# A change to a kernel

A Trainium2 kernel in raw Bass. Each change is traced through the code before it is run; then its result is given, and at the end why.

## The inputs

From the reference program:

~~~python
D_MODEL = 1024
BATCH = 1
SEQ = 128
DEPTH = 1
DEC_BATCH = 1
DEC_SEQ = 1024
PAST_LEN = 128
GRID_W = 64
CONV_WIDTH = 1024
HGRN_HEADS = 8
HGRN_DK = 128
HGRN_DV = 128
HGRN_KW = HGRN_HEADS * HGRN_DK
HGRN_VW = HGRN_HEADS * HGRN_DV
CHUNK = 32
N_EXPERTS = 16
EC_CAPACITY_FACTOR = 2
D_EXPERT = 1024
EPS = 1e-6
PROJ_WIDTHS = (CONV_WIDTH, CONV_WIDTH, CONV_WIDTH, HGRN_KW, HGRN_KW, HGRN_KW,
               HGRN_VW, HGRN_VW, D_MODEL, D_MODEL)
PROJ_TOTAL = sum(PROJ_WIDTHS)
kernel_name = "hybrid_diffusion_conv_hgrn2_ec_moe_step"
_drawn_inputs = setup_inputs
def setup_inputs(seed: int = 0) -> dict:
    key = jax.random.key(seed)
    ks = jax.random.split(key, 24)
    n = jax.random.normal
    D = D_MODEL
    return {
        'x_prompt': n(ks[0], (BATCH, SEQ, D), jnp.float32),
        'x_sample': n(ks[1], (DEC_BATCH, DEC_SEQ, D), jnp.float32),
        'state_hgrn': 0.5 * n(ks[2], (DEC_BATCH, DEPTH, 2, HGRN_HEADS, HGRN_DK, HGRN_DV), jnp.float32),
        'c': n(ks[3], (DEC_BATCH, D), jnp.float32),
        'c_ctx': n(ks[4], (D,), jnp.float32),
        'w_ada': 0.5 * D ** -0.5 * n(ks[5], (DEPTH, D, 6 * D), jnp.float32),
        'b_ada': 0.02 * n(ks[6], (DEPTH, 6 * D), jnp.float32),
        'norm1': 1.0 + 0.05 * n(ks[7], (DEPTH, D), jnp.float32),
        'w_in': D ** -0.5 * n(ks[8], (DEPTH, D, PROJ_TOTAL), jnp.float32),
        'conv_w': 0.5 * n(ks[9], (DEPTH, 3, CONV_WIDTH), jnp.float32),
        'conv_b': 0.02 * n(ks[10], (DEPTH, CONV_WIDTH), jnp.float32),
        'hgrn_lb': 0.1 * n(ks[11], (2, DEPTH + 1, HGRN_KW), jnp.float32),
        'hgrn_onorm': 1.0 + 0.05 * n(ks[12], (DEPTH, HGRN_VW), jnp.float32),
        'w_out_a': CONV_WIDTH ** -0.5 * n(ks[13], (DEPTH, CONV_WIDTH, D), jnp.float32),
        'w_out_b': HGRN_VW ** -0.5 * n(ks[14], (DEPTH, HGRN_VW, D), jnp.float32),
        'w_o': D ** -0.5 * n(ks[15], (DEPTH, D, D), jnp.float32),
        'norm2': 1.0 + 0.05 * n(ks[16], (DEPTH, D), jnp.float32),
        'w_router': D ** -0.5 * n(ks[17], (DEPTH, D, N_EXPERTS), jnp.float32),
        'w_e_gate': D ** -0.5 * n(ks[18], (DEPTH, N_EXPERTS, D, D_EXPERT), jnp.float32),
        'w_e_up': D ** -0.5 * n(ks[19], (DEPTH, N_EXPERTS, D, D_EXPERT), jnp.float32),
        'w_e_down': D_EXPERT ** -0.5 * n(ks[20], (DEPTH, N_EXPERTS, D_EXPERT, D), jnp.float32),
        'final_norm': 1.0 + 0.05 * n(ks[21], (D,), jnp.float32),
    }
def setup_inputs(seed=0):
    import zlib
    import numpy as np
    out = dict(_drawn_inputs(seed))
    spreads = {}
    factors = {'state_hgrn': 8.0, 'conv_b': 8.0, 'hgrn_onorm': 8.0, 'norm2': 5.164}
    for name, (base, spread) in spreads.items():
        noise = np.random.default_rng([zlib.crc32(name.encode()), seed]).standard_normal(out[name].shape)
        drawn = base * np.exp(spread * noise) if base else spread * noise
        out[name] = __import__('jax').numpy.asarray(drawn.astype(out[name].dtype))
    for name, factor in factors.items():
        out[name] = (out[name] * factor).astype(out[name].dtype)
    return out
~~~

## The kernel

This version passes the check below. Parts that the changes do not touch are left out, as marked.

~~~python
from contextlib import ExitStack
import numpy as np
import concourse.bass as bass
from concourse import mybir
from concourse.alu_op_type import AluOpType as ALU
ACT = mybir.ActivationFunctionType
AX = mybir.AxisListType
F32 = mybir.dt.float32
F32R = mybir.dt.float32r
U32 = mybir.dt.uint32
BF16 = mybir.dt.bfloat16
ds = bass.ds
P = 128
D = 1024
KT = D // P
TL = 8
TN = TL + 1
CTX = TL
T = TN * P
NCH = 3
CH = T // NCH
# ... lines 22 to 24 left out
NE = 16
CAP_L = 2 * TL * P // NE
# ... lines 27 to 33 left out
C_TOK = C_IOTA + P
C_END = C_TOK + 2 * TN
C_GRP = C_END + P + 1
NCOL = 11
def shape_constants():
# ... lines 39 to 47 left out
    c[:, C_END:C_END + P] = np.where(t % 32 < CAP_C, t % 32 + 1, -1)
    c[:, C_END + P] = np.where(np.arange(P) % 32 < CAP_C, np.arange(P) // 32, 4 * T + np.arange(P) // 32 * CAP_C + np.arange(P) % CAP_C)
# ... lines 50 to 63 left out
def trunk(nc, x_prompt, x_sample, state, cond, c_ctx, w_ada, b_ada, norm1, w_in, conv_w, conv_b,
          hgrn_lb, onorm, w_out_a, w_out_b, w_o, norm2, w_router, w_eg, w_eu, w_ed, final_norm,
          consts, y_prompt, y_sample, new_state, upto="all"):
    ctx = ExitStack()
    with ctx:
# ... lines 69 to 71 left out
        def sem(name):
            stage_sems.append(nc.alloc_semaphore(name))
            return stage_sems[-1]
# ... lines 75 to 87 left out
        PS = [ctx.enter_context(nc.psum_tensor(f"bank{i}", [P, 512], F32)) for i in range(8)]
# ... lines 89 to 91 left out
        CST = keep("CST", [P, C_END])
# ... lines 93 to 107 left out
        def settled(eng):
            eng.sem_inc(passed["pool" if eng is nc.gpsimd else "sp"], 1)
# ... lines 110 to 176 left out
        def chunk_parts(n):
            lo_, hi_ = n * CH, (n + 1) * CH
            cuts = [(lo_, min(hi_, TL * P), 1)]
# ... lines 180 to 182 left out
        def opening_sync(sp):
            sp.dma_start(CR[0:1, :], c_ctx.rearrange("(a n) -> a n", a=1)).then_inc(cond_in, 16)
            sp.dma_start(CR[1:2, :], cond).then_inc(cond_in, 16)
            sp.dma_start(CST[:], consts[:, 0:C_END]).then_inc(const_in, 16)
# ... lines 187 to 205 left out
        def opening_act(act):
# ... lines 207 to 241 left out
            for n in range(NCH):
                cols = slice(n * CH, (n + 1) * CH)
                for k in range(4, KT):
                    for lo_, hi_, c in chunk_parts(n):
                        h = HT_FULL[:, 1, k, lo_:hi_]
# ... lines 247 to 298 left out
        def opening_vector(dve):
# ... lines 300 to 311 left out
            nc.vector.tensor_tensor(LBS[:], LBI[:, 0, :], LBI[:, 1, :], ALU.add).then_inc(lb_step, 1)
# ... lines 313 to 317 left out
            nc.vector.tensor_scalar(LBO[:, 1, :], LBO[:, 0, :], -1.0, 1.0, ALU.mult, ALU.add) \
# ... lines 319 to 341 left out
            nc.vector.tensor_tensor(MODX[:].rearrange("p b i -> p (b i)"), PS[1][:],
                                    BIX[:].rearrange("p b i -> p (b i)"), ALU.add).then_inc(mod_fix, 1)
            dve.wait_ge(mod_fix, 1)
            nc.vector.scalar_tensor_tensor(MODX[:, 2:4], MODX[:, 2:4], 1.0, NIX[:],
                                           ALU.add, ALU.mult).then_inc(mod_fix, 1)
            dve.wait_ge(mod_t, 1)
            for dst, lo_ in ((SH1T, 0), (A1T, 256)):
                ins = nc.vector.tensor_copy(dst[:], PS[3][:, lo_:lo_ + 256].rearrange("p (k r) -> p k r", r=32)[:, :, 0:2])
# ... lines 350 to 355 left out
            for n in range(NCH):
                cols = slice(n * CH, (n + 1) * CH)
                for k in range(4):
                    for lo_, hi_, c in chunk_parts(n):
                        h = HT_FULL[:, 1, k, lo_:hi_]
                        ins = nc.vector.tensor_scalar(h, h, A1T[:, k, c:c + 1], SH1T[:, k, c:c + 1],
                                                      ALU.mult, ALU.add)
# ... lines 363 to 415 left out
        STEPS = F_STEPS + A_STEPS + G_STEPS
# ... lines 417 to 504 left out
        def release(eng, g, j):
            kind = STEPS[j][0]
            kinds = {"f": "fw", "w": "fw", "q": "qo", "o": "qo", "g": "gh", "h": "gh"}.get(kind, kind)
            before = sum(1 for s in STEPS[:j + 1] if s[0] in kinds)
            s, per = {"fw": (z_read, 6), "v": (v_read, 3), "qo": (qo_read, 6), "x": (x_read, 3), "c": (cg_read, 3),
                      "b": (bg_read, 3), "gh": (gate_read, 6)}[kinds]
            eng.wait_ge(s, g * per + before + (per if kinds == "gh" else 0))
# ... lines 512 to 541 left out
        with nc.Block() as block:
# ... lines 543 to 604 left out
            def _(pe):
# ... lines 606 to 655 left out
                def score(g, t):
                    m, base = t // 2, t % 2 * P
# ... lines 658 to 662 left out
                    def block_of(out, of, level_k, level_q, ks, qs, size):
                        return nc.tensor.matmul(out[ks:ks + size, qs:qs + size],
                                                of[:, level_k, base + ks:base + ks + size],
                                                of[:, level_q, base + qs:base + qs + size], start=True, stop=True)
# ... lines 667 to 906 left out
            def _(dve):
# ... lines 908 to 912 left out
                def key_z(g, i):
                    d, n = i // NCH, i % NCH
                    dve.wait_ge(z_sig, g * 6 + i + 1)
                    nc.vector.tensor_scalar(KK[:, d, n * CH:(n + 1) * CH], ZS[:, i % 2], CWP[:, 9 + d:10 + d],
                                            CWP[:, 7 + d:8 + d], ALU.mult, ALU.add).then_inc(k_made, 1)
                def sums(g, i):
# ... lines 919 to 921 left out
                    nc.vector.tensor_tensor_scan(x, RM[:], x, 0.0, ALU.mult, ALU.add).then_inc(scanned, 1)
# ... lines 923 to 944 left out
                def update(g, i):
# ... lines 946 to 957 left out
                    for d in range(2):
                        here = tile_of(s, d)
                        there = here + (1 if d == 0 else -1)
                        ins = nc.vector.scalar_tensor_tensor(
                            SS[:, d, there, :], SS[:, d, here, :], DEC[:, d, here:here + 1],
                            src[:, d * P:(d + 1) * P], ALU.mult, ALU.add)
# ... lines 964 to 991 left out
                def mask(g, t):
# ... lines 993 to 1001 left out
                    nc.vector.tensor_tensor(SM[:, t % 2], SM2[:, 0], SM2[:, 1], ALU.add).then_inc(masked, 1)
# ... lines 1003 to 1016 left out
                def conv_dve(g, j):
# ... lines 1018 to 1024 left out
                    if kind == "b":
                        cuts = [(0, CH, ROW)] if i < NCH - 1 else [(0, CH - P, ROW), (CH - P, CH, P)]
                        dve.wait_ge(tap1, g * 3 + i + 1)
                        for lo_, hi_, row in cuts:
                            cv = c[:, lo_:hi_].rearrange("p (r w) -> p r w", w=row)
                            uv = u[:, lo_:hi_].rearrange("p (r w) -> p r w", w=row)
                            ins = nc.vector.scalar_tensor_tensor(cv[:, :, 1:], uv[:, :, :row - 1], tap[0],
                                                                 cv[:, :, 1:], ALU.mult, ALU.add)
                        ins.then_inc(conv_left, 1)
                        dve.wait_ge(conv_left, g * 3 + i + 1)
                        for lo_, hi_, row in cuts:
                            cv = c[:, lo_:hi_].rearrange("p (r w) -> p r w", w=row)
                            uv = u[:, lo_:hi_].rearrange("p (r w) -> p r w", w=row)
                            ins = nc.vector.scalar_tensor_tensor(cv[:, :, :row - 1], uv[:, :, 1:], tap[2],
                                                                 cv[:, :, :row - 1], ALU.mult, ALU.add)
# ... lines 1040 to 1173 left out
        MP = mg("MP", [P, 2, CH])
# ... lines 1175 to 1197 left out
        with nc.Block() as block:
# ... lines 1199 to 1303 left out
            def _(dve):
# ... lines 1305 to 1313 left out
                def gate(s, p, m, n):
# ... lines 1315 to 1323 left out
                    else:
                        part = MP[:, j % 2]
                        nc.vector.tensor_tensor(part, PS[j % 4][:, 0:CH], GL[:, j % 4], ALU.mult) \
                          .then_inc(sg_used, 1)
                        dve.wait_ge(sg_used, step + 5)
                        nc.vector.tensor_tensor(out, out, part.unsqueeze(1), ALU.add).then_inc(m_sum, 1)
# ... lines 1330 to 1333 left out
                def mod_rows(b):
# ... lines 1335 to 1337 left out
                    nc.vector.tensor_tensor(BI[0:98, b], PS[4 + b % 2][0:98, 0:64], BI[0:98, b],
                                            ALU.add).then_inc(am_row, 1)
                    if b == 11:
                        dve.wait_ge(am_row, 12)
                        nc.vector.scalar_tensor_tensor(BI[0:98, 8:12], BI[0:98, 8:12], 1.0, NI[0:98],
                                                       ALU.add, ALU.mult).then_inc(am_fix, 1)
# ... lines 1344 to 1364 left out
                            if n == 0:
                                mod_rows(KT + 4 * s + m)
        next_stage()
# ... lines 1368 to 1379 stand in the diff
        WOH = nc.alloc_sbuf_tensor_at("WOH", [P, 4, KT, GW], F32R, offset=W_OFF + 4 * SLOT)
        WOL = nc.alloc_sbuf_tensor_at("WOL", [P, 4, KT, GW], F32R, offset=WED_OFF)
        MIXL = nc.alloc_sbuf_tensor_at("MIXL", [P, KT, T], F32R, offset=hi - KT * T * 4)
        after_w = WED_OFF + 4 * SLOT
        mx = Region(nc, after_w, hi - KT * T * 4)
        G1 = mx("G1", [P, 2, D])
        SH2 = mx("SH2", [P, 2, D])
        A2 = mx("A2", [P, 2, D])
        XL = mx("XL", [P, 2, D])
        X1 = mx("X1", [P, 2, D])
        H2 = mx("H2", [P, 2, D])
        MH_FULL = nc.alloc_sbuf_tensor_at("MH_FULL", [P, 2, D], F32, offset=mx.at)
        MH = mx("MH", [P, 2, KT, P], F32R)
        RS2 = mx("RS2", [P, 2, TN])
        SMX = mx("SMX", [P, 3, TN])
        LEX = mx("LEX", [P, 2, NE])
        GRP = mx("GRP", [P, 3, P])
        sl = Region(nc, hi - KT * T * 4, hi)
        AFG = sl("AFG", [P, P])
        ABOVE = sl("ABOVE", [P, P])
        EQUAL = sl("EQUAL", [P, P])
# ... lines 1401 to 1407 stand in the diff
        modv_in = sem("modv_in")
        wr_in = sem("wr_in")
        spare_in = sem("spare_in")
# ... lines 1411 to 1415 left out
        mix_mm = sem("mix_mm")
# ... lines 1417 to 1433 left out
        aft_made = sem("aft_made")
        topk = sem("topk")
        ta_init = sem("ta_init")
        ta_part = sem("ta_part")
        pos_made = sem("pos_made")
# ... lines 1439 to 1444 stand in the diff
        thr_all = sem("thr_all")
        counted = sem("counted")
        tallied = sem("tallied")
# ... lines 1448 to 1450 left out
        with nc.Block() as block:
            @block.sync
            def _(sp):
                for i, dst in enumerate((G1, SH2, A2)):
                    for c in range(2):
# ... lines 1456 to 1461 stand in the diff
                    sp.dma_start(XL[:, i % 2], x_rows[t]).then_inc(xl_in[i % 2], 16)
                sp.dma_start(x1_d[T:T + CAP_C, :], x_prompt[0, 0:CAP_C, :]).then_inc(spare_in, 16)
                sp.dma_start(h2_d[T:T + CAP_C, :], x_prompt[0, 0:CAP_C, :]).then_inc(spare_in, 16)
                for q in range(4):
                    expert_rows(sp, q)
                sp.wait_ge(mix_mm, 2 * TN)
# ... lines 1468 to 1473 stand in the diff
                nc.gpsimd.memset(POST[:], 0.0).then_inc(ta_init, 1)
                nc.gpsimd.memset(HALF1[:], -1.0)
                nc.gpsimd.memset(HALF2[:], -1.0).then_inc(lists_set, 1)
# ... lines 1477 to 1480 left out
                for i, t in enumerate(ORDER):
# ... lines 1482 to 1484 left out
                    nc.gpsimd.tensor_tensor(X1[:, i % 2], X1[:, i % 2], XL[:, i % 2], ALU.add) \
# ... lines 1486 to 1489 left out
                    nc.gpsimd.tensor_tensor(H2[:, i % 2], H2[:, i % 2], SH2[:, c], ALU.add).then_inc(h2_made, 1)
# ... lines 1491 to 1506 left out
            def _(pe):
                def mix_part(i, h, first, last):
                    t = ORDER[i]
                    for n in range(first, last):
                        j, k = n // KT, n % KT
                        a, b = PARTS[j]
                        if i == 0 and a == 1 and k == 0:
                            pe.wait_ge(wo_lo, 2 * h + 2)
                        if h == 0 and b == 1 and k == 0:
                            pe.wait_ge(mix_lo, i + 1)
                        lhs = MIXL[:, k, t * P:(t + 1) * P] if b else MH[:, i % 2, k, :]
                        ins = nc.tensor.matmul(PS[2 * (i % 2) + h][:], lhs,
                                               (WOH, WOL)[a][:, 2 * h:2 * h + 2, k, :],
                                               start=(n == 0), stop=(n == 3 * KT - 1))
                    if last == 3 * KT:
                        ins.then_inc(mix_mm, 1)
                def mix_ready(i, h):
                    if h == 0:
                        pe.wait_ge(mix_hi, i + 1)
                    if i == 0:
                        pe.wait_ge(wo_hi, 2 * h + 2)
                    if i >= 2:
                        pe.wait_ge(x1_g, 2 * (i - 2) + h + 1)
                def mix_half(i, h):
                    mix_ready(i, h)
                    mix_part(i, h, 0, 3 * KT)
                def rows_t(i):
                    pe.wait_ge(h2_made, i + 1)
                    if i:
                        pe.wait_ge(h2_sb, 2 * i)
                    for h in range(2):
                        for k in range(4 * h, 4 * h + 4):
                            ins = nc.tensor.transpose(PS[4 + h][:, (k % 4) * P:(k % 4 + 1) * P],
                                                      H2[:, i % 2, k * P:(k + 1) * P], IDENT)
                        ins.then_inc(h2_t, 1)
                def router(i):
                    pe.wait_ge(h2_sb, 2 * i + 2)
# ... lines 1544 to 1549 stand in the diff
                                               stop=(k == KT - 1))
                    ins.then_inc(logits, 1)
                def affinity_t(i):
                    t = ORDER[i]
                    pe.wait_ge(aff_made, i + 1)
                    if i:
                        pe.wait_ge(aft_made, i)
                    nc.tensor.transpose(PS[7][0:NE, 0:P], TA[:, t, 0:NE], IDENT).then_inc(aff_t, 1)
                for i in range(TL):
                    mix_half(i, 0)
                    if i >= 2:
                        router(i - 2)
                    mix_half(i, 1)
                    if i >= 1:
                        rows_t(i - 1)
                    if i >= 2:
# ... lines 1566 to 1579 stand in the diff
                router(TL)
                affinity_t(TL)
                pe.wait_ge(grp_in, 16)
# ... lines 1583 to 1594 stand in the diff
                nc.tensor.transpose(PS[0][:, 0:NE], CUMC[:], IDENT[0:NE, 0:NE]).then_inc(pos_t, 1)
            @block.scalar
            def _(act):
                def mix_high(i):
# ... lines 1599 to 1645 left out
            def _(dve):
# ... lines 1647 to 1652 left out
                def residual(i, h):
# ... lines 1654 to 1656 left out
                    dve.wait_ge(mix_mm, 2 * i + h + 1)
# ... lines 1658 to 1671 left out
                def softmax_max(i):
                    dve.wait_ge(logits, i + 1)
                    nc.vector.tensor_reduce(SMX[:, 0, i:i + 1], PS[6][:, 0:NE], AX.X, ALU.max,
                                            negate=True).then_inc(lg_max, 1)
                def softmax_end(i):
                    dve.wait_ge(lg_exp, i + 1)
                    nc.vector.reciprocal(SMX[:, 2, i:i + 1], SMX[:, 1, i:i + 1]).then_inc(lg_rec, 1)
                    dve.wait_ge(lg_rec, i + 1)
                    if i == 0:
                        dve.wait_ge(ta_init, 3)
                    nc.vector.tensor_scalar(TA[:, ORDER[i], 0:NE], LEX[:, i % 2], SMX[:, 2, i:i + 1], None,
                                            ALU.mult).then_inc(aff_made, 1)
                def affinity_rows(i):
                    if i == 0:
                        dve.wait_ge(lists_set, 1)
                    dve.wait_ge(aff_t, i + 1)
                    nc.vector.tensor_copy(LIST_OF[i], PS[7][0:NE, 0:P]).then_inc(aft_made, 1)
                n = [0]
                def chained(ins):
# ... lines 1691 to 1699 stand in the diff
                        chained(nc.vector.max(best, lists))
                        chained(nc.vector.match_replace(lists, best, lists, -1.0))
# ... lines 1702 to 1709 stand in the diff
                                            ALU.subtract).then_inc(wo_lo, 1)
                    if slot == 1:
                        mix_low(0)
                mix_low(1)
                for i in range(TL):
                    residual(i, 0)
# ... lines 1716 to 1753 stand in the diff
                best_of_both(TOP2, TOP1[0:NE, :])
                nc.vector.tensor_reduce(THR[:], TOP1[0:NE, :], AX.X, ALU.min).then_inc(thr_made, 1)
                chained(nc.vector.tensor_scalar(SELC[:], HALF2[64:64 + NE, 0:P], 0.0, None, ALU.is_lt))
                dve.wait_ge(thr_all, 1)
                for i, (out, op) in enumerate(((ABOVE, ALU.is_gt), (EQUAL, ALU.is_equal))):
                    chained(nc.vector.tensor_scalar(out[:], AFG[:], PS[3][:, 0:1], None, op))
                    nc.vector.tensor_tensor_scan(COUNT[:, i], out[:], out[:], 0.0, ALU.add, ALU.max) \
                      .then_inc(counted, 1)
                chained(nc.vector.tensor_tensor_scan(CUMC[:], SELC[:], SELC[:], 0.0, ALU.add, ALU.max))
# ... lines 1763 to 1773 stand in the diff
                nc.vector.scalar_tensor_tensor(PLACE[:], PLACE[:], base, ABOVE[:], ALU.subtract, ALU.mult) \
                  .then_inc(place_made, 1)
                dve.wait_ge(pos_t, 1)
                nc.vector.tensor_copy(POST[:, CTX, 0:NE], PS[0][:, 0:NE])
                dve.wait_ge(place_t, 1)
                nc.vector.tensor_copy(POST[:, 0:TL, 0:NE], PS[2][:, P:2 * P].rearrange("p (t e) -> p t e", t=TL)) \
                  .then_inc(post_made, 1)
        if upto == "mixing":
            return
# ... lines 1783 to 1789 stand in the diff
        IDX = ex("IDX", [P, 3, NE], U32)
        TW = ex("TW", [P, 2, NE])
        TOK4 = ex("TOK4", [P, 1])
        XG = ex("XG", [P, D])
        XC = ex("XC", [P, GW])
        XFC_OFF = ex.at + NE % 2 * KT * CAP_L * 4
        XH = ex("XH", [P, 2, KT, CAP_L], F32R)
        XL2 = ex("XL2", [P, 2, KT, CAP_L], F32R)
        XCT = ex("XCT", [P, 2, 2, P])
        SG = ex("SG", [P, D])
        SGC = ex("SGC", [P, GW])
        HH = ex("HH", [P, KT, CAP_L], F32R)
        HL = ex("HL", [P, KT, CAP_L], F32R)
        HC = ex("HC", [P, 2, P])
        YS = ex("YS", [P, D])
        YC = ex("YC", [P, GW])
        NR_ = 5
        WH = ex("WH", [P, NR_, 2, D], F32R)
        WL = ex("WL", [P, NR_, 2, D], F32R)
        h2_quarters = h2_d.rearrange("t (a n) -> (t a) n", a=4)
        FN = ex("FN", [P, D])
        OHT = ex("OHT", [P, P])
        TOKF = ex("TOKF", [P, 1])
        RS3 = ex("RS3", [P, 2, TN + 1])
# ... lines 1814 to 1821 stand in the diff
        used = sem("used")
        ctx_used = sem("ctx_used")
        oh_made = sem("oh_made")
        place = sem("place")
        tok4 = sem("tok4")
        idx_made = sem("idx_made")
        xg_in = sem("xg_in")
        x_t = sem("x_t")
        xh_made = sem("xh_made")
        xl_made = sem("xl_made")
# ... lines 1832 to 1853 left out
        f_out = sem("f_out")
        y_stored = [sem(f"y_stored{i}") for i in range(2)]
        y_rows = [y_sample[0, t * P:(t + 1) * P, :] for t in range(TL)] + [y_prompt[0]]
# ... lines 1857 to 1862 stand in the diff
        def residual_tile(t):
            return XF8[:, t] if t < TL else XFC[:] if t == CTX else XG[:]
        NORM_ORDER = list(range(TL)) + [SLOTS, CTX]
        def done(eng, kind, e):
            eng.wait_ge(used, at(kind, e, 3) + 1)
            eng.wait_ge(ctx_used, at(kind, e, 3) + 1)
# ... lines 1869 to 1875 stand in the diff
                      .then_inc(g2_in, 16)
                for q in range(8, NQ):
                    sp.wait_ge(ctx_used, q - 7)
# ... lines 1879 to 1881 left out
                sp.wait_ge(y_out, 32 * LAST)
                done(sp, "u", LAST)
# ... lines 1884 to 1892 left out
            def _(pool):
                def fetch(e):
                    pool.wait_ge(idx_made, 2 * e + 2)
# ... lines 1896 to 1902 left out
                def add_rows(e):
# ... lines 1904 to 1906 left out
                    pool.indirect_dma_start(x1_d, bass.IndirectOffsetOnAxis(IDX[:, 0, e:e + 1], 0), YS[:], None,
                                            compute_op=ALU.add).then_inc(y_out, 16)
                    pool.indirect_dma_start(x1_quarters, bass.IndirectOffsetOnAxis(IDX[:, 2, e:e + 1], 0), YC[:],
                                            None, compute_op=ALU.add).then_inc(y_out, 16)
                fetch(0)
                fetch(1)
                for e in range(NE):
                    if e + 2 < NE:
                        fetch(e + 2)
                    if e < LAST:
                        add_rows(e)
                pool.wait_ge(y_out, 32 * LAST)
                pool.wait_ge(x_t, 3 * NE)
                pool.indirect_dma_start(XG[:], None, x1_d, bass.IndirectOffsetOnAxis(IDX[:, 0, LAST:LAST + 1], 0)) \
# ... lines 1921 to 1924 left out
                pool.indirect_dma_start(y_sample[0], bass.IndirectOffsetOnAxis(IDX[:, 0, LAST:LAST + 1], 0), XG[:],
# ... lines 1926 to 1928 left out
            def _(pe):
                def places(e):
                    pe.wait_ge(oh_made, e + 1)
                    for t in range(TL):
                        nc.tensor.matmul(PS[6][:, 384:389], OH[:, t, :], TB[:, t, e, :],
                                         start=(t == 0), stop=(t == TL - 1))
                    nc.tensor.matmul(PS[6][:, 392:397], OH[:, CTX, :], TB[:, CTX, e, :],
                                     start=True, stop=True).then_inc(place, 1)
                def rows_t(e):
                    pe.wait_ge(xg_in, 32 * e + 32)
                    if e:
# ... lines 1940 to 1946 stand in the diff
                        ins = nc.tensor.transpose(PS[6][:, GW + c * P:GW + (c + 1) * P], XC[:, c * P:(c + 1) * P], IDENT)
                    ins.then_inc(x_t, 1)
                def hidden_t(e):
# ... lines 1950 to 1958 left out
                def slot(q):
                    kind, e, kp = ORDER_W[q]
                    bank = {"g": 0, "u": 2, "d": 4}[kind]
                    ctx_out = {"g": PS[6][:, 0:GW], "u": PS[7][:, 0:GW], "d": PS[7][:, GW:2 * GW]}[kind]
# ... lines 1963 to 1971 stand in the diff
                            if e:
                                pe.wait_ge(ys_made, 3 * e)
                        if kind == "u" and e:
                            pe.wait_ge(hl_made, 2 * e)
                    pe.wait_ge(h_made, q + 1)
# ... lines 1977 to 1982 stand in the diff
                    pe.wait_ge(l_made, q + 1)
                    for kk in range(2):
                        k = 2 * kp + kk
                        for h in range(2):
# ... lines 1987 to 1992 stand in the diff
                        for c in range(kp - 3, kp + 1):
                            for k in (2 * c, 2 * c + 1):
                                lhs = (HC if kind == "d" else XCT[:, e % 2])[:, k % 2, 32 * c:32 * c + CAP_C]
# ... lines 1996 to 2001 left out
                        hidden_t(e - 1)
                    if kp == 1 and kind == "u" and e < LAST:
                        rows_t(e + 1)
# ... lines 2005 to 2017 stand in the diff
                pe.wait_ge(oht_made, 1)
                pe.wait_ge(ys_made, 3 * LAST + 3)
                for j in range(4):
# ... lines 2021 to 2024 left out
            def _(act):
# ... lines 2026 to 2029 left out
                    nc.scalar.activation(WH[:, q % NR_], WF[:, q % 8], ACT.Copy).then_inc(h_made, 1)
                def rows_high(e):
                    for h in range(2):
# ... lines 2033 to 2039 stand in the diff
                        done(act, "d", e - 1)
                    for h in range(2):
                        act.wait_ge(hid_t, 3 * e + h + 1)
# ... lines 2043 to 2064 left out
                for q in range(NQ):
                    kind, e, kp = ORDER_W[q]
                    if kind == "u" and kp == 2 and e < LAST:
# ... lines 2068 to 2070 left out
                    if (kind, kp) == ("d", 0) and e == LAST:
# ... lines 2072 to 2095 left out
            def _(dve):
                def one_hot(e):
                    if e:
                        dve.wait_ge(place, e)
                    for t in range(TN):
                        iota = CST[:, C_IOTA:C_IOTA + P] if t < TL else CX[:, 0:P]
                        ins = nc.vector.tensor_scalar(OH[:, t], iota, POST[:, t, e:e + 1], None, ALU.is_equal)
                    ins.then_inc(oh_made, 1)
                def numbers(e):
                    dve.wait_ge(place, e + 1)
                    for i, c in ((0, 384), (1, 392)):
                        nc.vector.tensor_reduce(TW[:, i, e:e + 1], PS[6][:, c + 2:c + 5], AX.X, ALU.add)
                        ins = nc.vector.tensor_scalar(IDX[:, i, e:e + 1], PS[6][:, c:c + 1], PS[6][:, c + 1:c + 2],
                                                      None, ALU.add)
                    ins.then_inc(idx_made, 1)
                    if e == LAST:
                        nc.vector.tensor_scalar(TOKF[:], PS[6][:, 392:393], PS[6][:, 393:394], None, ALU.add)
                    nc.vector.tensor_scalar(TOK4[:], PS[6][:, 392:393], PS[6][:, 393:394], 4.0,
                                            ALU.add, ALU.mult).then_inc(tok4, 1)
                    dve.wait_ge(tok4, e + 1)
                    nc.vector.tensor_tensor(IDX[:, 2, e:e + 1], TOK4[:], CX[:, P:P + 1], ALU.add).then_inc(idx_made, 1)
                def low(q):
                    dve.wait_ge(h_made, q + 1)
                    if q >= NR_:
                        dve.wait_ge(used, q - NR_ + 1)
                    nc.vector.tensor_tensor(WL[:, q % NR_], WF[:, q % 8], WH[:, q % NR_].bitcast(F32),
                                            ALU.subtract).then_inc(l_made, 1)
# ... lines 2123 to 2129 stand in the diff
                      .then_inc(xl_made, 1)
                def hidden(e):
                    done(dve, "u", e)
                    dve.wait_ge(g_silu, 3 * e + 3)
# ... lines 2134 to 2145 left out
                def results(e):
                    done(dve, "d", e)
                    if e:
                        dve.wait_ge(y_out, 32 * e)
                    nc.vector.scalar_tensor_tensor(YC[:], PS[7][:, GW:2 * GW], TW[:, 1, e:e + 1], G2C[:],
                                                   ALU.mult, ALU.mult).then_inc(ys_made, 1)
                    for h in range(2):
# ... lines 2153 to 2169 stand in the diff
                    kind, e, kp = ORDER_W[q]
                    if (kind, kp) == ("g", 0) and e:
                        hidden(e - 1)
                    if (kind, kp) == ("g", 2) and e:
                        hidden_low(e - 1)
                    if (kind, kp) == ("d", 0) and e == LAST:
                        hidden(e)
                        hidden_low(e)
                    if (kind, kp) == ("d", 1) and e < LAST:
# ... lines 2179 to 2183 left out
                    if (kind, kp) == ("u", 2) and e < LAST:
                        rows_low(e + 1)
                    if (kind, kp) == ("u", 3):
                        if e + 2 < NE:
                            numbers(e + 2)
# ... lines 2189 to 2192 left out
                nc.vector.tensor_scalar(OHT[:], CST[:, C_IOTA:C_IOTA + P], P * CTX - 1.0, TOKF[:],
                                        ALU.add, ALU.is_equal).then_inc(oht_made, 1)
# ... lines 2195 to 2202 left out
                dve.wait_ge(used, at("d", LAST, 3) + 1)
                dve.wait_ge(y_out, 32 * LAST)
                dve.wait_ge(xs_in, 16)
                for h in range(2):
                    cols = slice(512 * h, 512 * h + 512)
                    nc.vector.scalar_tensor_tensor(YS[:, cols], PS[4 + h][:], TW[:, 0, LAST:LAST + 1], G2[:, cols],
                                                   ALU.mult, ALU.mult).then_inc(ys_made, 1)
                for h in range(2):
                    cols = slice(512 * h, 512 * h + 512)
                    dve.wait_ge(ys_made, 3 * LAST + h + 1)
                    nc.vector.tensor_tensor(XG[:, cols], XG[:, cols], YS[:, cols], ALU.add).then_inc(slot_add, 1)
                dve.wait_ge(ctx_used, at("d", LAST, 3) + 1)
                nc.vector.scalar_tensor_tensor(YC[:], PS[7][:, GW:2 * GW], TW[:, 1, LAST:LAST + 1], G2C[:],
# ... lines 2216 to 2219 left out
                for j in range(4):
                    cols = slice(GW * j, GW * j + GW)
                    ins = nc.vector.tensor_tensor(XFC[:, cols], PS[j][:, 0:GW], XFC[:, cols], ALU.add)
# ... lines 2223 to 2244 left out
~~~

## The check

Each version is built for the chip and then run in the instruction-level simulator with its race detector on. The run must end, and the outputs must be finite and agree with the reference within bounds. A version can fail by a data race, a semaphore race, a deadlock, NaN or inf, wrong values, a read of memory that it has not written, or a refusal by the build. The simulator fills memory that was never written with NaN and refuses most reads of bytes that still belong to an earlier tile. The race detector takes semaphore waits and drains, with what follows from them, as order. Queue order serves between TensorE's matmuls and transposes, except in the row-tile case below; on another engine it does not order a compute instruction's write after an earlier compute instruction's read, whatever the distance. It also counts as data races, when nothing orders them, two engines on one PSUM bank and 32-partition quadrant, reads included; two matmuls from different row tiles of one tiling mode into one bank and quadrant; and two Pool instructions in which different Q7 cores both read or both write the same 16 partitions, the cores being counted from each operand's start partition. A wait on an engine's compute instruction covers its earlier compute instructions. Most reads of SBUF or PSUM bytes last written under another tensor's name are refused, padding included.

## Change 1, to the kernel above

~~~diff
--- before.py
+++ after.py
@@ -1368,12 +1368,13 @@
         mx = Region(nc, W_OFF + 8 * SLOT, WED_OFF)
         TB = mx("TB", [P, TN, NE + 1, 5], BF16)
         POST = mx("POST", [P, TN, NE + 1])
+        CX = mx("CX", [P, P + 1])
         after_tables = mx.at
         TA = mx("TA", [P, TN, NE])
         H2T = mx("H2T", [P, KT, P])
         HALF1 = mx("HALF1", [P, 2 * P])
         TOP1 = mx("TOP1", [P, P])
-        HALF2 = mx("HALF2", [P, 3 * P])
+        HALF2 = mx("HALF2", [P, 2 * P])
         TOP2 = mx("TOP2", [P, P])
         TOPR = mx("TOPR", [NE, P])
         WR = mx("WR", [P, KT, NE])
@@ -1401,7 +1402,7 @@
         COUNT = sl("COUNT", [P, 2, P])
         PLACE = sl("PLACE", [P, P])
         THR = sl("THR", [NE, 1])
-        TIE = sl("TIE", [P, 4])
+        TIE = sl("TIE", [P, 5])
         SELC = sl("SELC", [NE, P])
         CUMC = sl("CUMC", [NE, P])
         TR = sl("TR", [P, TN, NE])
@@ -1439,6 +1440,8 @@
         pos_t = sem("pos_t")
         post_made = sem("post_made")
         grp_in = sem("grp_in")
+        cx_in = sem("cx_in")
+        banks_set = sem("banks_set")
         lists_set = sem("lists_set")
         afg_t = sem("afg_t")
         thr_made = sem("thr_made")
@@ -1456,6 +1459,7 @@
                         sp.dma_start(dst[:, c], mod_d[c, i].partition_broadcast(P)).then_inc(modv_in, 16)
                 sp.dma_start(WR[:], w_router[0].rearrange("(k p) e -> p k e", p=P)).then_inc(wr_in, 16)
                 sp.dma_start(GRP[:], consts[:, C_GRP:C_GRP + 3 * P].rearrange("p (a n) -> p a n", a=3)).then_inc(grp_in, 16)
+                sp.dma_start(CX[:], consts[:, C_END:C_END + P + 1]).then_inc(cx_in, 16)
                 for i, t in enumerate(ORDER):
                     if i >= 2:
                         sp.wait_ge(x1_made, i - 1)
@@ -1468,6 +1472,7 @@
                 for q in range(4, 8):
                     expert_rows(sp, q)
                 sp.wait_ge(spare_in, 32)
+                sp.wait_ge(cx_in, 16)
             @block.gpsimd
             def _(pool):
                 nc.gpsimd.memset(TA[:], 0.0).then_inc(ta_init, 1)
@@ -1544,6 +1549,7 @@
                     if i:
                         pe.wait_ge(lg_exp, i)
                     else:
+                        pe.wait_ge(banks_set, 1)
                         pe.wait_ge(wr_in, 16)
                     for k in range(KT):
                         ins = nc.tensor.matmul(PS[6][:, 0:NE], H2T[:, k, :], WR[:, k, :], start=(k == 0),
@@ -1566,14 +1572,15 @@
                         affinity_t(i - 2)
                 mix_half(TL, 0)
                 router(TL - 2)
+                mix_ready(TL, 1)
+                mix_part(TL, 1, 0, 6)
+                rows_t(TL - 1)
+                mix_part(TL, 1, 6, 12)
                 affinity_t(TL - 2)
-                mix_ready(TL, 1)
-                mix_part(TL, 1, 0, 12)
-                rows_t(TL - 1)
+                router(TL - 1)
                 mix_part(TL, 1, 12, 18)
-                router(TL - 1)
+                affinity_t(TL - 1)
                 mix_part(TL, 1, 18, 3 * KT)
-                affinity_t(TL - 1)
                 pe.wait_ge(x1_g, 2 * TL)
                 nc.tensor.transpose(PS[2][:, 0:P], TA[:, 0:TL, :].rearrange("p t e -> p (t e)"), IDENT).then_inc(afg_t, 1)
                 rows_t(TL)
@@ -1583,12 +1590,10 @@
                 pe.wait_ge(thr_made, 1)
                 nc.tensor.matmul(PS[3][:, 0:1], GRP[0:NE, 2, :], THR[:], start=True, stop=True).then_inc(thr_all, 1)
                 pe.wait_ge(counted, 2)
-                above, equal = COUNT[:, 0, P - 1:P], COUNT[:, 1, P - 1:P]
-                nc.tensor.matmul(PS[3][:, 8:9], GRP[:, 0, :], above, start=True, stop=False)
-                nc.tensor.matmul(PS[3][:, 8:9], GRP[:, 1, :], equal, start=False, stop=True)
-                nc.tensor.matmul(PS[3][:, 9:10], GRP[:, 1, :], above, start=True, stop=True)
-                nc.tensor.matmul(PS[3][:, 10:11], GRP[:, 1, :], equal, start=True, stop=True)
-                nc.tensor.matmul(PS[3][:, 11:12], GRP[:, 0, :], above, start=True, stop=True).then_inc(tallied, 1)
+                totals = COUNT[:, :, P - 1:P].rearrange("p a o -> p (a o)")
+                for i in range(2):
+                    ins = nc.tensor.matmul(PS[3][:, 8 + 2 * i:10 + 2 * i], GRP[:, i, :], totals, start=True, stop=True)
+                ins.then_inc(tallied, 1)
                 pe.wait_ge(place_made, 1)
                 nc.tensor.transpose(PS[2][:, P:2 * P], PLACE[:], IDENT).then_inc(place_t, 1)
                 pe.wait_ge(pos_made, 1)
@@ -1691,9 +1696,8 @@
                     ins.then_inc(topk, 1)
                     n[0] += 1
                     dve.wait_ge(topk, n[0])
-                LIST_OF = [HALF1[32 * (i // 2):32 * (i // 2) + NE, i % 2 * P:i % 2 * P + P] for i in range(4)]
-                LIST_OF += [HALF2[0:NE, P:2 * P]] + [HALF2[32:32 + NE, i * P:(i + 1) * P] for i in range(3)]
-                LIST_OF += [HALF2[64:64 + NE, 0:P]]
+                LIST_OF = [HALF1[32 * (i // 2):32 * (i // 2) + NE, i % 2 * P:i % 2 * P + P] for i in range(6)]
+                LIST_OF += [HALF2[0:NE, 0:P], HALF2[0:NE, P:2 * P], HALF2[64:64 + NE, 0:P]]
                 def rounds(first, last, lists, top):
                     for r in range(first, last):
                         best = top[:, 8 * r:8 * r + 8]
@@ -1702,8 +1706,10 @@
                 def best_of_both(top, out):
                     chained(nc.vector.tensor_copy(TOPR[:], top[32:32 + NE, ::-1]))
                     chained(nc.vector.tensor_tensor(out, top[0:NE, :], TOPR[:], ALU.max))
-                rounds1 = lambda a, b: rounds(a, b, HALF1[0:32 + NE, :], TOP1[0:32 + NE])
+                rounds1 = lambda a, b: rounds(a, b, HALF1[0:64 + NE, :], TOP1[0:64 + NE])
                 rounds2 = lambda a, b: rounds(a, b, HALF2[0:64 + NE, :], TOP2[0:64 + NE])
+                nc.vector.memset(PS[6][:], 0.0)
+                nc.vector.memset(PS[7][:], 0.0).then_inc(banks_set, 1)
                 for slot in range(4):
                     dve.wait_ge(wo_hi, slot + 1)
                     nc.vector.tensor_tensor(WOL[:, slot], WED[:, slot], WOH[:, slot].bitcast(F32),
@@ -1716,38 +1722,42 @@
                     residual(i, 1)
                     if i + 2 < TN:
                         mix_low(i + 2)
-                    if i == 6:
-                        dve.wait_ge(aft_made, 4)
-                        rounds1(0, 4)
-                    if i == 7:
-                        rounds1(8, 12)
+                    if i == TL - 1:
+                        affinity_rows(5)
+                        dve.wait_ge(aft_made, 6)
+                        rounds1(0, 3)
                     scaled(i)
-                    if i:
+                    if 0 < i < TL - 1:
                         softmax_max(i - 1)
                         softmax_end(i - 1)
-                    if i >= 2:
+                    if i >= 2 and i < TL - 1:
                         affinity_rows(i - 2)
-                    if i == 6:
-                        rounds1(4, 8)
-                    if i == 7:
-                        rounds1(12, 16)
-                        best_of_both(TOP1, HALF2[0:NE, 0:P])
+                rounds1(3, 5)
+                softmax_max(TL - 2)
+                rounds1(5, 6)
+                softmax_end(TL - 2)
                 residual(TL, 0)
+                rounds1(6, 10)
                 affinity_rows(TL - 2)
                 softmax_max(TL - 1)
+                rounds1(10, 11)
                 softmax_end(TL - 1)
+                rounds1(11, 13)
                 affinity_rows(TL - 1)
+                rounds1(13, 16)
+                best_of_both(TOP1, HALF2[32:32 + NE, 0:P])
+                chained(nc.vector.tensor_copy(HALF2[32:32 + NE, P:2 * P], TOP1[64:64 + NE]))
                 dve.wait_ge(aft_made, TL)
-                rounds2(0, 2)
                 residual(TL, 1)
-                rounds2(2, 6)
+                rounds2(0, 4)
                 scaled(TL)
-                rounds2(6, 14)
+                rounds2(4, 12)
                 dve.wait_ge(afg_t, 1)
-                dve.wait_ge(mix_mm, 2 * TN)
                 chained(nc.vector.tensor_copy(AFG[:], PS[2][:, 0:P]))
                 softmax_max(TL)
+                rounds2(12, 13)
                 softmax_end(TL)
+                rounds2(13, 14)
                 affinity_rows(TL)
                 dve.wait_ge(aft_made, TN)
                 rounds2(14, 16)
@@ -1763,11 +1773,13 @@
                 nc.vector.tensor_tensor(CUMC[:], CUMC[:], SELC[:], ALU.mult).then_inc(pos_made, 1)
                 dve.wait_ge(tallied, 1)
                 dve.wait_ge(counted, 2)
-                left, most, base, before = (TIE[:, i:i + 1] for i in range(4))
-                chained(nc.vector.tensor_copy(before, PS[3][:, 9:10]))
-                chained(nc.vector.tensor_scalar(left, PS[3][:, 8:9], float(CAP_L), 0.0, ALU.add, ALU.max))
-                chained(nc.vector.tensor_scalar(most, PS[3][:, 11:12], -1.0, -float(CAP_L), ALU.mult, ALU.add))
-                chained(nc.vector.scalar_tensor_tensor(base, PS[3][:, 10:11], most, before, ALU.max, ALU.add))
+                left, most, base, before, spare = (TIE[:, i:i + 1] for i in range(5))
+                all_above, above_before, equal_before = (PS[3][:, c:c + 1] for c in (8, 10, 11))
+                nc.vector.tensor_copy(before, above_before)
+                nc.vector.tensor_scalar(most, all_above, -1.0, -float(CAP_L), ALU.mult, ALU.add)
+                chained(nc.vector.tensor_scalar(spare, equal_before, float(CAP_L), None, ALU.add))
+                nc.vector.tensor_scalar(left, all_above, spare, 0.0, ALU.add, ALU.max)
+                chained(nc.vector.scalar_tensor_tensor(base, equal_before, most, before, ALU.max, ALU.add))
                 chained(nc.vector.scalar_tensor_tensor(EQUAL[:], COUNT[:, 1], left, EQUAL[:], ALU.is_le, ALU.mult))
                 chained(nc.vector.scalar_tensor_tensor(PLACE[:], COUNT[:, 1], left, COUNT[:, 0], ALU.min, ALU.add))
                 chained(nc.vector.tensor_tensor(ABOVE[:], ABOVE[:], EQUAL[:], ALU.add))
@@ -1783,7 +1795,6 @@
         next_stage()
         NX = CAP_L + CAP_C
         ex = Region(nc, after_tables, hi)
-        CX = ex("CX", [P, P + 1])
         G2 = ex("G2", [P, D])
         G2C = ex("G2C", [P, GW])
         OH = ex("OH", [P, TN, P], BF16)
@@ -1814,8 +1825,6 @@
         XF8 = nc.alloc_sbuf_tensor_at("XF8", [P, TL, D], F32, offset=W_OFF)
         XFC = nc.alloc_sbuf_tensor_at("XFC", [P, D], F32, offset=XFC_OFF)
         x1_quarters = x1_d.rearrange("t (a n) -> (t a) n", a=4)
-        cx_in = sem("cx_in")
-        ctx_zero = sem("ctx_zero")
         g2_in = sem("g2_in")
         h_made = sem("h_made")
         l_made = sem("l_made")
@@ -1857,6 +1866,8 @@
         LAST = NE - 1
         NQ = len(ORDER_W)
         LEAD = 3
+        def row_bank(e, h):
+            return h if e else 2 + h
         def at(kind, e, kp):
             return ORDER_W.index((kind, e, kp))
         SLOTS = TN
@@ -1869,7 +1880,6 @@
         with nc.Block() as block:
             @block.sync
             def _(sp):
-                sp.dma_start(CX[:], consts[:, C_END:C_END + P + 1]).then_inc(cx_in, 16)
                 sp.dma_start(G2[:], mod_d[1, 3].partition_broadcast(P)).then_inc(g2_in, 16)
                 for j in range(4):
                     sp.dma_start(G2C[32 * j:32 * j + 32], mod_d[0, 3, GW * j:GW * j + GW].partition_broadcast(32)) \
@@ -1940,7 +1950,7 @@
                         pe.wait_ge(g_silu, 3 * e)
                     for h in range(2):
                         for k in range(4 * h, 4 * h + 4):
-                            ins = nc.tensor.transpose(PS[h][:, (k % 4) * P:(k % 4 + 1) * P],
+                            ins = nc.tensor.transpose(PS[row_bank(e, h)][:, (k % 4) * P:(k % 4 + 1) * P],
                                                       XG[:, k * P:(k + 1) * P], IDENT)
                         ins.then_inc(x_t, 1)
                     for c in range(2):
@@ -1963,9 +1973,10 @@
                     hi_, lo_ = (HH, HL) if kind == "d" else (XH[:, e % 2], XL2[:, e % 2])
                     if kp == 0:
                         if kind == "g":
-                            pe.wait_ge(xh_made, 2 * e + 2)
-                            pe.wait_ge(xl_made, 3 * e + 3)
-                            pe.wait_ge(idx_made, 2 * min(e + 1, LAST) + 2)
+                            pe.wait_ge(xh_made, 2 * e + 2 if e else 1)
+                            if e:
+                                pe.wait_ge(xl_made, 3 * e + 3)
+                                pe.wait_ge(idx_made, 2 * min(e + 1, LAST) + 2)
                         if kind == "d":
                             pe.wait_ge(hh_made, 3 * e + 3)
                             pe.wait_ge(hl_made, 2 * e + 2)
@@ -1977,6 +1988,8 @@
                     for kk in range(2):
                         k = 2 * kp + kk
                         for part in (hi_, lo_):
+                            if q == 0 and part is lo_:
+                                pe.wait_ge(xl_made, 1)
                             for h in range(2):
                                 nc.tensor.matmul(PS[bank + h][:], part[:, k, :], WH[:, q % NR_, kk, 512 * h:512 * h + 512],
                                                  start=(k == 0 and part is hi_), stop=False)
@@ -1987,6 +2000,8 @@
                             ins = nc.tensor.matmul(PS[bank + h][:], hi_[:, k, :], WL[:, q % NR_, kk, 512 * h:512 * h + 512],
                                                    start=False, stop=(k == KT - 1))
                     ins.then_inc(used, 1)
+                    if q == 3:
+                        pe.wait_ge(idx_made, 4)
                     if kp % 4 == 3:
                         if kind == "u" and kp == 3 and e:
                             pe.wait_ge(ys_made, 3 * e - 2)
@@ -2005,13 +2020,13 @@
                     if kp == 2 and kind == "u" and e + 2 < NE:
                         pe.wait_ge(xl_made, 3 * e + 6)
                         places(e + 2)
-                pe.wait_ge(ctx_zero, 1)
                 places(0)
                 pe.wait_ge(idx_made, 2)
                 rows_t(0)
-                pe.wait_ge(xl_made, 3)
-                places(1)
                 for q in range(NQ):
+                    if q == 1:
+                        pe.wait_ge(xl_made, 3)
+                        places(1)
                     if q == at("d", LAST, 0):
                         hidden_t(LAST)
                     slot(q)
@@ -2033,7 +2048,7 @@
                         act.wait_ge(x_t, 3 * e + h + 1)
                         if e >= 2:
                             done(act, "u", e - 2)
-                        nc.scalar.activation(XH[:, e % 2, 4 * h:4 * h + 4], PS[h][:].rearrange("p (k n) -> p k n", k=4),
+                        nc.scalar.activation(XH[:, e % 2, 4 * h:4 * h + 4], PS[row_bank(e, h)][:].rearrange("p (k n) -> p k n", k=4),
                                              ACT.Copy).then_inc(xh_made, 1)
                 def hidden_high(e):
                     if e:
@@ -2123,7 +2138,7 @@
                 def rows_low(e):
                     for h in range(2):
                         dve.wait_ge(xh_made, 2 * e + h + 1)
-                        nc.vector.tensor_tensor(XL2[:, e % 2, 4 * h:4 * h + 4], PS[h][:].rearrange("p (k n) -> p k n", k=4),
+                        nc.vector.tensor_tensor(XL2[:, e % 2, 4 * h:4 * h + 4], PS[row_bank(e, h)][:].rearrange("p (k n) -> p k n", k=4),
                                                 XH[:, e % 2, 4 * h:4 * h + 4].bitcast(F32), ALU.subtract).then_inc(xl_made, 1)
                     dve.wait_ge(x_t, 3 * e + 3)
                     nc.vector.tensor_copy(XCT[:, e % 2], PS[6][:, GW:2 * GW].rearrange("p (c n) -> p c n", c=2)) \
@@ -2153,17 +2168,14 @@
                         cols = slice(512 * h, 512 * h + 512)
                         nc.vector.scalar_tensor_tensor(YS[:, cols], PS[4 + h][:], TW[:, 0, e:e + 1], G2[:, cols],
                                                        ALU.mult, ALU.mult).then_inc(ys_made, 1)
-                nc.vector.memset(PS[6][:], 0.0)
-                nc.vector.memset(PS[7][:], 0.0).then_inc(ctx_zero, 1)
-                dve.wait_ge(cx_in, 16)
                 one_hot(0)
                 numbers(0)
                 one_hot(1)
                 low(0)
                 rows_low(0)
-                numbers(1)
                 for q in range(1, LEAD):
                     low(q)
+                numbers(1)
                 one_hot(2)
                 dve.wait_ge(g2_in, 80)
                 for q in range(NQ):
~~~

### Trace

1. Hunks in order.
- Region: `CX` [P,129] moves ahead of `after_tables`; `HALF2` narrows from 3P to 2P.
- `TIE` grows from 4 to 5 columns.
- New semaphores `cx_in` and `banks_set` in the mixing stage.
- SP loads `CX` there and waits for it at its end.
- PE: `router(0)` waits for `banks_set`. The tail order around `rows_t(7)`, `affinity_t(6)`, `router(7)` and `affinity_t(7)` changes.
- Tally: four output columns of PS[3] from two matmuls.
- DVE: new `LIST_OF`, `rounds1` over 80 partitions, memsets of PS[6] and PS[7], rescheduled rounds. `dve.wait_ge(mix_mm, 2 * TN)` is removed and the tie arithmetic rewritten.
- Experts: the CX load, `cx_in`, `ctx_zero` and memsets leave. Expert 0's rows go to PS[2] and PS[3] (`row_bank`). Waits of slot 0 loosen, `places(1)` moves to q = 1, and `numbers(1)` follows `low(2)`.

2. Space and ownership of CX. The first region changes by 516 − 512 = +4 bytes before rounding. `ex` starts 544 bytes later and loses 544, 516 rounded up to a multiple of 32. `TIE` adds 4 bytes inside the 36,864-byte MIXL area. CX has one writer, the DMA of 129 columns, and `sp.wait_ge(cx_in, 16)` precedes the block's end; the readers `one_hot` and `numbers` are in the next block. `ex` begins after CX, so nothing there overlays it.

3. Lists. `range(6)` gives i = 0,1 rows 0–15, 2,3 rows 32–47, 4,5 rows 64–79 of HALF1. Tiles 6 and 7 are HALF2 rows 0–15, and context is rows 64–79, columns 0–127. Rows 32–47 take the best 128 of groups 0 and 32, then `TOP1[64:64 + NE]`. Is the top 128 of all eight tiles preserved? `CAP_L` = 2·8·128/16 = 128, 16 rounds of 8 give 128 per group, and max against the reversed list yields the top 128 of two sorted lists. The final merge joins TOP2 groups 0 and 32, covering every tile. Context gets rounds 14 and 15 only, 16 removals, as before. Padding is −1 from the memset that `lists_set` covers. Both inputs of the max start at partition 0, and output starts 32 and 64 are quadrant bounds.

4. DVE ordering among the rounds. Do the rounds race with the list writers? `rounds1(0, 3)` follows `affinity_rows(5)` and `dve.wait_ge(aft_made, 6)`. Each round step is chained. `rounds2(0, 4)` follows `dve.wait_ge(aft_made, TL)` and a chained copy. `affinity_rows(TL)` overwrites rows 64–79 after chained round 13, then `aft_made` 9 is awaited. All ordered.

5. Deadlock in mixing. DVE at i = 6 runs softmax 5 and affinity_rows 4; PE at i = 7 runs router(5), rows_t(6), affinity_t(5). The last needs `aff_made` 6 and `aft_made` 5, both from DVE i = 6, so `affinity_rows(5)` at i = 7 is reachable. Then `scaled(7)`. `softmax_max(6)` needs `logits` 7: mix_half(8,0) needs `x1_g` 13 and `mix_lo` 9, already produced. PE's rows_t(7) needs `h2_made` 8, after `scaled(7)`. affinity_t(6) needs `aff_made` 7 and `aft_made` 6. router(7) needs `lg_exp` 7, and affinity_t(7) needs `aff_made` 8 and `aft_made` 7. DVE issues residual(8,1), which wants `mix_mm` 18, only after softmax_end(7) and affinity_rows(7), so the later final mix_part closes no cycle. ACT's lines are left out; relative to them `softmax_end(7)` still precedes `residual(TL, 1)`.

6. H2T reuse: could rows_t(7) let the copy overwrite H2T under router(6)? router(6) is issued before `mix_part(TL, 1, 0, 6)` and so before rows_t(7); matmuls complete in program order on TensorE. rows_t(8) likewise follows router(7).

7. The removed `mix_mm` wait. AFG overlays MIXL, whose last reader is mix_part(8,0). `residual(TL, 1)` itself waits `mix_mm` ≥ 2·8+1+1 = 18 = 2·TN earlier on DVE, so the removed line is redundant.

8. Bank memsets. `banks_set` sits on the PS[7] memset and covers the PS[6] one. `router(0)` waits before PE's first PS[6] write, and affinity_t(0), PE's first PS[7] write, follows it. What stays stale for the experts? Logits stay in PS[6] columns 0–15 on all rows, affinities in PS[7] rows 0–15. Context matmuls write rows 32c..32c+15, so PS[6] rows 16–31 of each quadrant keep finite logits. The same rows of PS[7] are still zero when the experts start, and the selected stationary columns are 32c..32c+15. YC reads PS[7] columns 256–511, whose spare rows are still zero. No NaN and no changed real row.

9. Tally. Old left = CAP_L + G0·above + G1·equal. New columns: 8 = G0·above, 9 = G0·equal, 10 = G1·above, 11 = G1·equal. `spare` = col 11 + CAP_L and `left` = max(col 8 + spare, 0) agree; `most` from col 8, `before` from col 10 and `base` from col 11 agree. The second `start=True` clears bits and not data, and nothing accumulates later. `rearrange("p a o -> p (a o)")` merges a step-128 axis of 2 with an axis of size 1, describable as one step; the builder's handling is not visible. The chained `spare` covers `before` and `most`, and the chained `base` covers `left`. Each instruction has at most one PSUM tensor input.

10. Expert start. rows_t(0) fills PS[2] and PS[3]; ACT and DVE read the same banks through `row_bank`. Slot 0 writes PS[0] and PS[1], reads k = 0,1, and `xh_made` 1 covers k = 0–3. `pe.wait_ge(xl_made, 1)` stands before the low part. Before q = 1, `xl_made` 3 covers both halves and XCT, so PS[2] and PS[3] are drained before any "u" slot. ORDER_W's definition is left out.

11. PS[6] around `places(1)`. XCT's read ends by `xl_made` 3, and places(1) then writes columns 384–396. DVE `numbers(1)` reads after `place` 2. The next PE access to PS[6] is the context group at q = 3, behind `pe.wait_ge(idx_made, 4)`; the second increment of `numbers(1)` follows all its PSUM reads. Can DVE stall? Slot 0 needs l_made 1 and xl_made 1, and places(1) needs oh_made 2; all precede `numbers(1)`. low(1) and low(2) wait only on ACT, with q < NR_ = 5. Fetch(1), after `idx_made` 4, is needed first by rows_t(1) inside a "u" slot. TOK4's rewrite is ordered because places(1) follows PE's `idx_made` 2 wait.

12. Weighing. No fault is met. The riskiest new access is the PS[6] context group at q = 3 beside `numbers(1)`, closed by `pe.wait_ge(idx_made, 4)`. The residual doubts are the unseen ACT order and the rearrange with a unit axis. The forecast is a pass.

Verdict before the run: it passes the check (chance of passing: 83 in 100).

### Result

The version passed the check. It also gave the right result on a Trainium2 chip.

## Why change 1 passed

A near version failed with a data race:

~~~text
PsumBankConflict: PSUM bank conflict (core 0): PE WRITE(bank0) and the earlier DVE READ(bank0) both use PSUM bank 0, partitions 0-31, and nothing orders them: the earlier instruction is DVE instruction #2080 and engine PE is only synchronized with DVE instructions through #2069.
Prior Instruction I-21212 : DVE TensorTensor wait:S[xh_made]>=1 out=[dt.float32r@XL2_14299_set:[[2048, 128], [1, 512]]] in=[dt.float32@bank0_set:[[512, 128], [1, 512]], dt.float32@XH_14298_set:[[2048, 128], [1, 512]]] op=AluOpType.subtract  update:S[xl_made]++1
[cut]
~~~

From that version to this one:

~~~diff
--- before.py
+++ after.py
@@ -1867,4 +1867,6 @@
         NQ = len(ORDER_W)
         LEAD = 3
+        def row_bank(e, h):
+            return h if e else 2 + h
         def at(kind, e, kp):
             return ORDER_W.index((kind, e, kp))
@@ -1949,5 +1951,5 @@
                     for h in range(2):
                         for k in range(4 * h, 4 * h + 4):
-                            ins = nc.tensor.transpose(PS[h][:, (k % 4) * P:(k % 4 + 1) * P],
+                            ins = nc.tensor.transpose(PS[row_bank(e, h)][:, (k % 4) * P:(k % 4 + 1) * P],
                                                       XG[:, k * P:(k + 1) * P], IDENT)
                         ins.then_inc(x_t, 1)
@@ -2047,5 +2049,5 @@
                         if e >= 2:
                             done(act, "u", e - 2)
-                        nc.scalar.activation(XH[:, e % 2, 4 * h:4 * h + 4], PS[h][:].rearrange("p (k n) -> p k n", k=4),
+                        nc.scalar.activation(XH[:, e % 2, 4 * h:4 * h + 4], PS[row_bank(e, h)][:].rearrange("p (k n) -> p k n", k=4),
                                              ACT.Copy).then_inc(xh_made, 1)
                 def hidden_high(e):
@@ -2137,5 +2139,5 @@
                     for h in range(2):
                         dve.wait_ge(xh_made, 2 * e + h + 1)
-                        nc.vector.tensor_tensor(XL2[:, e % 2, 4 * h:4 * h + 4], PS[h][:].rearrange("p (k n) -> p k n", k=4),
+                        nc.vector.tensor_tensor(XL2[:, e % 2, 4 * h:4 * h + 4], PS[row_bank(e, h)][:].rearrange("p (k n) -> p k n", k=4),
                                                 XH[:, e % 2, 4 * h:4 * h + 4].bitcast(F32), ALU.subtract).then_inc(xl_made, 1)
                     dve.wait_ge(x_t, 3 * e + 3)
~~~

The likeliest break is the loosened start of slot 0. Before its first matmul the only wait on the rows is now `pe.wait_ge(xh_made, 2 * e + 2 if e else 1)`, so its high matmuls write PS[0] and PS[1] while ACT and DVE may still be reading expert 0's transposed rows. `pe.wait_ge(xl_made, 1)` stands only before the low part.

`return h if e else 2 + h` keeps this right: expert 0's transposes of `XG`, the ACT copy and the DVE subtraction all use PS[2] and PS[3]. `pe.wait_ge(xl_made, 3)` before slot 1 then covers both subtractions, and through their `xh_made` waits ACT's reads.

The near version used `PS[h]` in those three places. Its message names a DVE subtract that waits for `xh_made` ≥ 1, reads bank0 and increments `xl_made`: expert 0's first `rows_low` subtraction, #2080, while PE was synchronized only through #2069. The PE instruction is cut from the message, which keeps only `PE WRITE(bank0)`; likely it is slot 0's first high matmul. A like clash of ACT's second copy with bank 1 is likely there too, not run.

The earlier kernel used the same banks, protected by `pe.wait_ge(xl_made, 3 * e + 3)`. The deciding rule, two engines on one bank and quadrant must be ordered, comes from the message; the Trainium skill's PSUM page says the same of the chip.

The trace in hindsight. The forecast was right. Step 10 decided it: it put the rows in PS[2] and PS[3], slot 0 in PS[0] and PS[1], and closed the drain with `xl_made` 3. Step 12 named a different access as the riskiest.

Step 7 is false in "whose last reader is mix_part(8,0)": `lhs = MIXL[...] if b` does not test h, so half 1 reads MIXL too. The wait it cites, `mix_mm` 18, covers both halves, so its conclusion stands.

Steps 5 and 10 rested on left-out ACT lines and on `ORDER_W`. The pass settles for the build the doubt over `rearrange("p a o -> p (a o)")`, and for this run the unseen ACT order.

To carry over. When a change lets the first matmuls start before every reader of the transposed rows has finished, check that their output banks differ from the banks those readers still use, and that a later wait drains those banks before their next write.
